# A change to a kernel

A Trainium2 kernel in Tile for eight cores. Each change is traced through the code before it is run; then its result is given, and at the end why.

## The inputs

From the reference program:

~~~python
D_MODEL = 1024
BATCH = 1
SEQ = 1024
DEPTH = 1
CHUNK = 64
Q_BLOCK = 128
SB_HEAD_DIM = 64
SB_HEADS = D_MODEL // 128
SB_WIDTH = SB_HEADS * SB_HEAD_DIM
SSM_WIDTH = D_MODEL // 2
SSM_GROUP = 16
SSM_GROUPS = SSM_WIDTH // SSM_GROUP
SSM_STATE = 64
N_MEM = 256
XA_HEADS = 4
XA_HEAD_DIM = D_MODEL // XA_HEADS
D_FF = 11 * D_MODEL // 4
CONV_WIDTH = 3
RMS_EPS = 1e-6
IN_WIDTH = 3 * SB_WIDTH + SSM_WIDTH + 2 * D_MODEL
kernel_name = "hybrid_stickbreak_s5_memxattn_convffn"
_drawn_inputs = setup_float32
def setup_float32(seed: int = 0) -> dict:
    key = jax.random.key(0)
    ks = jax.random.split(key, 32)
    L, D, G, P, C = DEPTH, D_MODEL, SSM_GROUPS, SSM_STATE, SSM_GROUP
    gain = lambda k: 1.0 + _normal(k, (L, D), 0.05)
    return {
        "x": _normal(ks[0], (BATCH, SEQ, D), 1.0),
        "mem": _normal(ks[1], (BATCH, N_MEM, D), 1.0),
        "norm_mix_pre": gain(ks[2]),
        "norm_mix_post": gain(ks[3]),
        "w_in": _normal(ks[4], (L, D, IN_WIDTH), D ** -0.5),
        "b_gate": _normal(ks[5], (L, 2 * D), 0.01),
        "ssm_a_re": -0.5 + _normal(ks[6], (L, G, P), 0.01),
        "ssm_a_im": jnp.pi * jnp.arange(P, dtype=jnp.float32)[None, None, :] + _normal(ks[7], (L, G, P), 0.01),
        "ssm_log_dt": jax.random.uniform(ks[8], (L, G), jnp.float32, math.log(1e-3), math.log(1e-1)),
        "ssm_b_re": _normal(ks[9], (L, G, P, C), (2 * C) ** -0.5),
        "ssm_b_im": _normal(ks[10], (L, G, P, C), (2 * C) ** -0.5),
        "ssm_c_re": _normal(ks[11], (L, G, C, P), (2 * P) ** -0.5),
        "ssm_c_im": _normal(ks[12], (L, G, C, P), (2 * P) ** -0.5),
        "ssm_d": _normal(ks[13], (L, SSM_WIDTH), 1.0),
        "ssm_w_glu": _normal(ks[14], (L, SSM_WIDTH, SSM_WIDTH), SSM_WIDTH ** -0.5),
        "ssm_b_glu": _normal(ks[15], (L, SSM_WIDTH), 0.01),
        "w_branch_attn": _normal(ks[16], (L, SB_WIDTH, D), SB_WIDTH ** -0.5),
        "w_branch_ssm": _normal(ks[17], (L, SSM_WIDTH, D), SSM_WIDTH ** -0.5),
        "w_out": _normal(ks[18], (L, D, D), D ** -0.5),
        "norm_xa_pre": gain(ks[19]),
        "norm_xa_post": gain(ks[20]),
        "norm_mem": gain(ks[21]),
        "xa_wq": _normal(ks[22], (L, D, D), D ** -0.5),
        "xa_wk": _normal(ks[23], (L, D, D), D ** -0.5),
        "xa_wv": _normal(ks[24], (L, D, D), D ** -0.5),
        "xa_wo": _normal(ks[25], (L, D, D), D ** -0.5),
        "norm_ffn_pre": gain(ks[26]),
        "norm_ffn_post": gain(ks[27]),
        "ffn_w_up": _normal(ks[28], (L, D, 2 * D_FF), D ** -0.5),
        "ffn_conv_w": _normal(ks[29], (L, CONV_WIDTH, 2 * D_FF), CONV_WIDTH ** -0.5),
        "ffn_conv_b": _normal(ks[30], (L, 2 * D_FF), 0.01),
        "ffn_w_down": _normal(ks[31], (L, D_FF, D), D_FF ** -0.5),
    }
def setup_float32(seed=0):
    import zlib
    import numpy as np
    out = dict(_drawn_inputs(seed))
    spreads = {}
    factors = {'b_gate': 8.0,
     'ssm_a_re': 64.0,
     'ssm_b_re': 3.708,
     'ssm_b_im': 3.676,
     'ssm_c_re': 3.647,
     'ssm_c_im': 3.682,
     'ssm_b_glu': 33.472,
     'ffn_conv_b': 7.978}
    for name, (base, spread) in spreads.items():
        noise = np.random.default_rng([zlib.crc32(name.encode()), seed]).standard_normal(out[name].shape)
        drawn = base * np.exp(spread * noise) if base else spread * noise
        out[name] = __import__('jax').numpy.asarray(drawn.astype(out[name].dtype))
    for name, factor in factors.items():
        out[name] = (out[name] * factor).astype(out[name].dtype)
    return out
def setup_inputs():
    return {k: jnp.asarray(v).astype(jnp.bfloat16) for k, v in setup_float32(0).items()}
~~~

## The kernel

This version passes the check below. Parts that the changes do not touch are left out, as marked.

~~~python
import numpy as np
import ml_dtypes
from concourse import mybir
import concourse.bass as bass
from concourse.libnrt import PhysicalAddress
from concourse.replica_groups import get_dma_mask_from_physical, logical_to_physical_core_id
AF = mybir.ActivationFunctionType
OP = mybir.AluOpType
BF = mybir.dt.bfloat16
F32 = mybir.dt.float32
AX = mybir.AxisListType
G8 = [list(range(8))]
EPS = 1e-6
MAGIC = 12582912.0
TWO_PI = 6.2831845
NT = 50 + 258
ARMS = 256
def input_shard_spec():
    a8 = ("core_a", "core_b", "hbm")
    ab = ("core_a", "core_b")
    return {
        "mem": (None, "hbm", None),
# ... lines 23 to 36 left out
def _bf16_consts():
    ident = np.eye(128, dtype=np.float32)
    kk = np.arange(128)[:, None]
    cc = np.arange(128)[None, :]
    negtri = -(kk >= cc).astype(np.float32)
    negones = -np.ones((128, 128), np.float32)
    mask = np.where(kk >= cc, -30000.0, 0.0).astype(np.float32)
    return np.concatenate([ident, negtri, negones, mask], axis=1).astype(ml_dtypes.bfloat16)
# ... lines 45 to 58 left out
def kernel(tc, ins, outs):
    nc = tc.nc
    V, A, PE, GP, SP = nc.vector, nc.scalar, nc.tensor, nc.gpsimd, nc.sync
# ... lines 62 to 64 left out
    K = 1024
    zones = {"misc": [0, 25 * K], "w": [25 * K, 84 * K], "mn": [84 * K, 116 * K],
             "work": [116 * K, 207 * K + 800], "ffn": [116 * K + 11264, 207 * K], "xr": [84 * K, 100 * K], "late": [0, 0]}
    with tc.sbuf_pool(name="S", bufs=1) as S, tc.psum_pool(name="P", bufs=1) as P:
        def T(zone, name, shape, dt=BF, at=None):
            n = 1
            for s in shape[1:]:
                n *= s
            n *= 4 if dt == F32 else 2
            n = (n + 31) // 32 * 32
            if at is None:
                at = zones[zone][0]
                zones[zone][0] += n
                assert zones[zone][0] <= zones[zone][1], (zone, name, zones[zone])
            return S.tile(list(shape), dt, name=name, offset=at)
        def MM(name="mm", shape=(128, 512), dt=F32):
            return P.tile(list(shape), dt, name=name, tag="mm", bufs=4)
        def TP(name="tp"):
            return P.tile([128, 1024], BF, name=name, tag="tp", bufs=2)
        def ACC(name="acc"):
            return P.tile([128, 512], F32, name=name, tag="acc", bufs=2)
        def mm(out, l, r, s, e):
            PE.matmul(out, l, r, start=s, stop=e)
        def fill(n, src):
            ps = ACC("warm")
            for i in range(n):
                mm(ps[:], src[:, 0:128], src[:, 0:512], True, True)
        def xchg(dst, src, rearrange=None, repeat=None, **kw):
            with tc.collective(replica_groups=G8, shared_outs=[dst[:]], sems=1) as cc:
                (r_,) = cc.sems
                if rearrange is not None:
                    n = cc.remote_dma_broadcast_einops(kw.pop("dview", dst[:]), src, remote_sem=r_, rearrange=rearrange, **kw)
                else:
                    n = cc.remote_dma_broadcast_einops(kw.pop("dview", dst[:]), src, remote_sem=r_, repeat=repeat)
                cc.wait_inc(r_, n, acquire=[dst[:]])
        cb = T("misc", "cb", [128, 512])
        ident, negtri, negones, maskm = [cb[:, i * 128:(i + 1) * 128] for i in range(4)]
        vec = T("misc", "vec", [128, 16], F32)
        vec2 = T("misc", "vec2", [128, 34], F32)
        cw = T("misc", "cw", [128, 24], F32)
        small = T("misc", "small", [128, 64], F32)
        sm2 = T("misc", "sm2", [128, 12], F32)
        negh = T("misc", "negh", [128, 8], F32)
        bhalf = T("misc", "bhalf", [128, 8], F32)
        ss = T("misc", "ss", [128, 48], F32)
        rs = T("misc", "rs", [128, 48], F32)
        sq4 = T("misc", "sq4", [128, 8], F32)
        xown = T("misc", "xown", [128, 1024])
        x1 = T("misc", "x1", [128, 1024])
        x2 = T("misc", "x2", [128, 1024])
        gB = [T("misc", f"gB{i}", [128, 1024]) for i in range(3)]
        gates = T("misc", "gates", [128, 8, 2, 128])
        yall = T("misc", "yall", [128, 4, 128])
        oall = T("misc", "oall", [128, 4, 128])
        wout = T("w", "wout", [128, 8, 1024])
        wba = T("w", "wba", [128, 4, 1024])
        wbs = T("w", "wbs", [128, 4, 1024])
        wglu = T("w", "wglu", [128, 4, 512])
        wglp = T("w", "wglp", [128, 4, 4, 128])
        wup0 = zones["w"][0]
        sp = T("w", "sp", [128, 4608])
        sps = T("w", "sps", [128, 3584])
        oT = T("w", "oT", [64, 1024])
        wdn = T("w", "wdn", [128, 3, 1024], at=wup0)
        mn0 = zones["mn"][0]
        Mall = T("mn", "Mall", [128, 8, 8, 128], at=mn0)
        Nall = T("mn", "Nall", [128, 8, 1024], at=mn0 + 16 * K)
        xin = T("mn", "xin", [128, 8, 1024])
        junk = T("mn", "junk", [128, 1024])
        junk2 = T("mn", "junk2", [128, 1024])
        cf = T("mn", "cf", [128, nC])
        ph = T("mn", "ph", [128, 4, NT], F32)
        mag = T("mn", "mag", [128, 4, 50], F32)
        braw = T("mn", "braw", [128, 2, 4, 16])
        craw = T("mn", "craw", [64, 4, 64])
        work0 = zones["work"][0]
        hT = T("work", "hT", [128, 8, 1024])
        wup = T("work", "wup", [128, 8, 704], at=work0)
        rows_g = T("work", "rows_g", [8, 128])
        rows_a = T("work", "rows_a", [8, 128])
        QT = T("work", "QT", [128, 1024])
        KT = T("work", "KT", [128, 1024])
        vsb = T("work", "vsb", [128, 8, 128])
        rows_c = T("work", "rows_c", [34, 128])
        rows_b = T("work", "rows_b", [4, 768])
        wi = T("work", "wi", [128, 8, 4, 64])
        wg = T("work", "wg", [128, 8, 2, 128])
        dtl = T("work", "dtl", [128, 4])
        memt = T("mn", "memt", [128, 1024])
        zones["late"] = [zones["work"][0], zones["work"][0] + 16 * K]
        wq = T("work", "wq", [128, 8, 256])
        wk = T("work", "wk", [128, 8, 256])
        wv = T("work", "wv", [128, 8, 256])
        wo = T("work", "wo", [128, 2, 1024])
        kT = T("work", "kTv", [128, 4, 128])
        def rowsrc(ap):
            return ap.rearrange("(r c) -> r c", c=128)
        w_in = ins["w_in"][0].rearrange("(k p) n -> p k n", p=128)
        xsrc = ins["x"][0].rearrange("(i p) n -> p i n", p=128)
        for lo, n in ((0, 1), (1, 1), (2, 2), (4, 2), (6, 2)):
            SP.dma_start(out=xin[:, lo:lo + n, :], in_=xsrc[:, lo:lo + n, :])
        A.dma_start(out=rows_a[0:4, :].rearrange("g (h p) -> g h p", h=2), in_=ins["ssm_a_re"][0].unsqueeze(1).to_broadcast([4, 2, 64]))
        A.dma_start(out=rows_a[4:8, :].rearrange("g (h p) -> g h p", h=2), in_=ins["ssm_a_im"][0].unsqueeze(1).to_broadcast([4, 2, 64]))
        A.dma_start(out=rows_g[:, :], in_=rowsrc(ins["norm_mix_pre"][0]))
        GP.dma_start(out=cb[:], in_=cb_d[:])
        GP.dma_start(out=dtl[:], in_=ins["ssm_log_dt"][0:1, :].to_broadcast([128, 4]))
        GP.dma_start(out=cf[:], in_=cf_d[:])
        GP.memset(negh[:], -0.5)
# ... lines 173 to 179 left out
        SP.dma_start(out=braw[0:64, 1], in_=ins["ssm_b_im"][0].rearrange("g p c -> p g c"))
        SP.dma_start(out=craw[:, 0:2, :], in_=ins["ssm_c_re"][0].rearrange("g c p -> (g c) p").unsqueeze(1).to_broadcast([64, 2, 64]))
        SP.dma_start(out=craw[:, 2:4, :], in_=ins["ssm_c_im"][0].rearrange("g c p -> (g c) p").unsqueeze(1).to_broadcast([64, 2, 64]))
        SP.dma_start(out=rows_c[30:34, :].rearrange("g (s c) -> g s c", c=16), in_=ins["ssm_d"][0].rearrange("(g c) -> g c", c=16).unsqueeze(1).to_broadcast([4, 8, 16]))
        SP.dma_start(out=rows_c[0:8, :], in_=rowsrc(ins["norm_xa_pre"][0]))
        SP.dma_start(out=rows_c[8:16, :], in_=rowsrc(ins["norm_mem"][0]))
        SP.dma_start(out=rows_c[16:24, :], in_=rowsrc(ins["norm_ffn_pre"][0]))
        SP.dma_start(out=memt[:], in_=ins["mem"][0])
        for w_, nm in ((wk, "xa_wk"), (wv, "xa_wv"), (wq, "xa_wq")):
            SP.dma_start(out=w_[:], in_=ins[nm][0].rearrange("(k p) n -> p k n", p=128))
        SP.dma_start(out=wo[:], in_=ins["xa_wo"][0].rearrange("(k p) n -> p k n", p=128))
        SP.dma_start(out=rows_c[24:28, :].rearrange("k (r a) -> k r a", a=16), in_=ins["ssm_b_glu"][0].rearrange("(r k a) -> k r a", k=4, a=16))
        SP.dma_start(out=rows_c[28:30, :], in_=ins["b_gate"][0].rearrange("(s n) -> s n", s=2)[:, bass.ds(pid * 128, 128)])
        for s in range(2):
            SP.dma_start(out=wg[:, :, s, :], in_=w_in[:, :, bass.ds(pid * 128 + 2048 + 1024 * s, 128)])
        for (w_, nm) in ((wglu, "ssm_w_glu"), (wbs, "w_branch_ssm"), (wba, "w_branch_attn")):
            src = ins[nm][0].rearrange("(r k a) n -> k r a n", r=8, k=4)
            for kt in range(4):
                SP.dma_start(out=w_[:, kt, :], in_=src[kt])
        for h in range(2):
            SP.dma_start(out=xown[64 * h:64 * h + 64, :], in_=ins["x"][0, bass.ds(pid * 64 + 512 * h, 64), :])
        SP.dma_start(out=wout[:], in_=ins["w_out"][0].rearrange("(k p) n -> p k n", p=128))
        for i, nm in enumerate(("norm_mix_post", "norm_xa_post", "norm_ffn_post")):
            SP.dma_start(out=gB[i][:], in_=ins[nm][0:1, :].to_broadcast([128, 1024]))
        cws = ins["ffn_conv_w"][0]
        cbs = ins["ffn_conv_b"][0].unsqueeze(0)
        for gv in range(2):
            c0 = 2816 * gv
            SP.dma_start(out=rows_b[0:3, 384 * gv:384 * gv + 352], in_=cws[:, bass.ds(pid * 352 + c0, 352)])
            SP.dma_start(out=rows_b[3:4, 384 * gv:384 * gv + 352], in_=cbs[:, bass.ds(pid * 352 + c0, 352)])
        def rstd(dst, src, eps=EPS):
            V.tensor_scalar(src, src, 1.0 / 1024, eps, OP.mult, OP.add)
            GP.tensor_tensor(dst, src, negh[:, 0:1], OP.pow)
        with tc.manual_schedule(engines={mybir.EngineType.Activation, mybir.EngineType.Pool}):
            with tc.manual_schedule(engines={mybir.EngineType.DVE}):
# ... lines 215 to 221 left out
                def sqx(E, i):
                    xi = xin[:, i, :]
                    if E is A:
                        A.activation(junk[:], xi, AF.Square, accum_out=ss[:, i:i + 1])
                    else:
                        V.tensor_tensor_reduce(junk2[:], xi, xi, 1.0, 0.0, OP.mult, OP.add, ss[:, i:i + 1])
                    GP.tensor_scalar(ss[:, i:i + 1], ss[:, i:i + 1], 1.0 / 1024, EPS, OP.mult, OP.add)
                    GP.tensor_tensor(rs[:, i:i + 1], ss[:, i:i + 1], negh[:, 0:1], OP.pow)
                def scx(i):
                    V.tensor_scalar(xin[:, i, :], xin[:, i, :], rs[:, i:i + 1], None, OP.mult)
                def xtrans(g, acts, after=()):
                    for kp in range(4):
                        tp = TP() if kp < 2 else P.tile([128, 1024], BF, name="tpm", tag="mm", bufs=4)
# ... lines 235 to 248 left out
                def qk(g):
                    ps = MM("qk")
                    for k in range(8):
                        mm(ps[:], wi[:, k, 0:2, :], hT[:, k, g * 512:(g + 1) * 512], k == 0, k == 7)
                    A.activation(QT[0:64, g * 512:(g + 1) * 512], ps[0:64, :], AF.Copy, scale=0.125)
                    V.tensor_copy(KT[0:64, g * 512:(g + 1) * 512], ps[64:128, :])
# ... lines 255 to 286 left out
                for g in range(4):
                    E = GP if g < 2 else V
# ... lines 289 to 307 left out
            PE.transpose(tp[:, 0:64], craw[:, 0:2, :].rearrange("p a b -> p (a b)"), ident[0:64, 0:64])
            PE.transpose(tp[:, 64:128], craw[:, 2:4, :].rearrange("p a b -> p (a b)"), ident[0:64, 0:64])
            V.tensor_copy(ct[:].rearrange("p a g c -> p (a g c)"), tp[:, 0:128])
            V.tensor_copy(cr[0:64], ct[0:64, 0])
# ... lines 312 to 321 left out
            def zmm(ps, c, kb, w, stop):
                q0 = (c + 1) * 512 - w
                diag = kb >= 4 * c
                mm(ps[:, 0:w], KT[:, kb * 128:(kb + 1) * 128], QT[:, q0:q0 + w], True, stop and not diag)
                if diag:
                    mm(ps[:, 0:128], ident, maskm, False, stop)
            for (c, kb) in order:
                off_, w = spo[c, kb]
                ps = MM("z")
                zmm(ps, c, kb, w, True)
                A.activation(sp[:, off_:off_ + w], ps[:, 0:w], AF.Softplus)
            A.activation(ph2[:], ph[:], AF.Sin, scale=TWO_PI)
# ... lines 334 to 361 left out
            V.tensor_copy(vsb[:, :, 0:64], ps[:].rearrange("p (i c) -> p i c", c=64))
            ups = ACC("ups")
            for s in range(8):
                for k in range(8):
                    mm(ups[:, s * 64:(s + 1) * 64], hT[:, k, s:1024:8], wi[:, k, 3, :], k == 0, k == 7)
            usb = T("work", "usb", [128, 4, 8, 16])
            V.tensor_copy(usb[:], ups[:].rearrange("p (s g c) -> p g s c", s=8, g=4))
            usT = T("work", "usT", [128, 4, 128])
            tp = TP()
            for g in range(4):
                PE.transpose(tp[:, g * 128:(g + 1) * 128], usb[:, g].rearrange("p s c -> p (s c)"), ident)
            V.tensor_copy(usT[:].rearrange("p a b -> p (a b)"), tp[:, 0:512])
            graw = T("xr", "graw", [128, 2, 1024])
            gsb = T("work", "gsb", [128, 8, 2, 128])
            for s in range(2):
                for g in range(2):
                    ps = MM("gps")
                    for k in range(8):
                        mm(ps[:], wg[:, k, s, :], hT[:, k, g * 512:(g + 1) * 512], k == 0, k == 7)
                    A.activation(graw[:, s, g * 512:(g + 1) * 512], ps[:], AF.Identity, scale=0.5, bias=bhalf[:, 4 + s:5 + s])
            bw = T("work", "bw", [128, 2, 4, 16], F32)
            ta = T("work", "ta", [128, 512], F32)
            tb = T("work", "tb", [128, 512], F32)
            V.tensor_scalar(cre1, tx[:, :, 48], -1.0, None, OP.add)
            V.tensor_copy(cim1, tx[:, :, 49])
# ... lines 387 to 399 left out
            tav = ta[:, 0:64].rearrange("p (g c) -> p g c", g=4)
            wreb = wre.unsqueeze(2).to_broadcast([128, 4, 16])
            wimb = wim.unsqueeze(2).to_broadcast([128, 4, 16])
            V.tensor_tensor(bw[:, 0], braw[:, 0], wreb, OP.mult)
            V.tensor_tensor(tav, braw[:, 1], wimb, OP.mult)
# ... lines 405 to 415 left out
            def outer2(E, a_, b_, dst, ca, ia, cb_, ib):
                tav4 = a_[:].rearrange("p (g m c) -> p g m c", g=4, m=8)
                tbv4 = b_[:].rearrange("p (g m c) -> p g m c", g=4, m=8)
                for (tv, c__, ti) in ((tav4, ca, ia), (tbv4, cb_, ib)):
                    E.tensor_tensor(tv, c__.unsqueeze(2).to_broadcast([128, 4, 8, 16]),
                                    tx[:, :, 8 * ti:8 * ti + 8].unsqueeze(3).to_broadcast([128, 4, 8, 16]), OP.mult)
                E.tensor_tensor(dst, tav4, tbv4, OP.add)
            outer2(V, ta, tb, blp[:, :, 0:8, :], bw[:, 0], 1, bw[:, 1], 2)
# ... lines 424 to 426 left out
            blT = T("work", "blT", [128, 8, 128])
            tp = TP()
            for g in range(4):
                PE.transpose(tp[:, g * 128:(g + 1) * 128], blp[:, g, 0:8, :].rearrange("p m c -> p (m c)"), ident)
                PE.transpose(tp[:, (4 + g) * 128:(5 + g) * 128], bl2[:, g].rearrange("p m c -> p (m c)"), ident)
            V.tensor_copy(blT[:].rearrange("p a b -> p (a b)"), tp[:])
            tsb = T("work", "tsb", [128, 4, 128])
            ps = MM("Tps")
            for g in range(4):
                for t in range(8):
                    mm(ps[:, g * 128 + t * 16:g * 128 + t * 16 + 16],
                       blp[:, g, 7 - t:15 - t, :].rearrange("p m c -> p (m c)"), cr[:, g, :], True, True)
            dcf = vec2[:, 30:34]
            for g in range(4):
                V.scalar_tensor_tensor(tsb[:, g, :], ident, dcf[:, g:g + 1], ps[:, g * 128:(g + 1) * 128], OP.mult, OP.add)
            vps, wps = MM("vps"), MM("wps")
            for g in range(4):
                mm(vps[:, g * 128:(g + 1) * 128], blT[:, g, :], usT[:, g, :], True, True)
                mm(wps[:, g * 128:(g + 1) * 128], blT[:, 4 + g, :], usT[:, g, :], True, True)
            za = ta[:].rearrange("p (g j) -> p g j", g=4)
            zb = tb[:].rearrange("p (g j) -> p g j", g=4)
# ... lines 448 to 452 left out
            for g in range(4):
                V.tensor_tensor_scan(zz[:, g, 1:129], r8[:, g:g + 1].to_broadcast([128, 128]), za[:, g, :], 0.0, OP.mult, OP.add)
            zc = T("work", "zc", [128, 4, 128])
            zs = T("work", "zs", [128, 4, 128])
            V.tensor_tensor(zc[:], zz[:, :, 0:128], tri[:, :, 50:178], OP.mult)
            V.tensor_tensor(zs[:], zz[:, :, 0:128], tri[:, :, 179:307], OP.mult)
            yps = MM("yps")
            for g in range(4):
                o = yps[:, g * 128:(g + 1) * 128]
                mm(o, usT[:, g, :], tsb[:, g, :], True, False)
                mm(o, zc[:, g, :], g1[:, g].rearrange("p t c -> p (t c)"), False, False)
                mm(o, zs[:, g, :], g2[:, g].rearrange("p t c -> p (t c)"), False, True)
            ysb = T("work", "ysb", [128, 512], F32)
            V.tensor_scalar(ysb[:], yps[:], 0.5, None, OP.mult)
            V.tensor_tensor(ta[:], ysb[:], ysb[:], OP.mult)
            V.tensor_scalar(ta[:], ta[:], 4 * 0.044715, 1.0, OP.mult, OP.add)
            V.tensor_tensor(ta[:], ta[:], ysb[:], OP.mult)
            mT = T("work", "mT", [128, 8, 128])
            tp = TP()
            for k in range(8):
                PE.transpose(tp[:, k * 128:(k + 1) * 128], memt[:, k * 128:(k + 1) * 128], ident)
            V.tensor_tensor(mT[:], tp[:].rearrange("p (k t) -> p k t", k=8), g_mem.unsqueeze(2).to_broadcast([128, 8, 128]), OP.mult)
            for kt in range(4):
                GP.tensor_copy(wglp[:, kt].rearrange("p k (r a) -> p k r a", a=16), wglu[:, kt, :].rearrange("p (r k a) -> p k r a", k=4, a=16))
            for gv in range(2):
                SP.dma_start(out=wup[:, :, gv * 352:gv * 352 + 352],
                             in_=ins["ffn_w_up"][0].rearrange("(k p) n -> p k n", p=128)[:, :, bass.ds(pid * 352 + 2816 * gv, 352)])
            wt = [T("xr", f"wt{i}", [128, 512]) for i in range(2)]
            yg = T("xr", "yg", [128, 8, 4, 16])
            yT = T("xr", "yT", [64, 1024])
            pat = dict(rearrange="R (k a) (S f) -> S R a k f", sizes=dict(a=16))
            gyo = tc.collective(replica_groups=G8, shared_outs=[gates[:], yall[:], oall[:]], sems=3)
            cc = gyo.__enter__()
            oTv = oT[:].rearrange("p (r h i) -> p h r i", h=2, i=64)
            for c in range(2):
                oacc = ACC("oacc")
                for n_, kb in enumerate(range(0, 4 * c + 4)):
                    off_, w = spo[c, kb]
                    ps = MM("z2")
                    zmm(ps, c, kb, w, False)
                    last = (c, kb) not in sso
                    mm(ps[:, 0:w], negtri, sp[:, off_:off_ + w], False, last)
                    if not last:
                        tl, so, sw = sso[c, kb]
                        mm(ps[:, w - sw:w], negones, tl[:, so:so + sw], False, True)
                    wtt = wt[n_ % 2]
                    A.activation(wtt[:, 0:w], ps[:, 0:w], AF.Exp)
                    mm(oacc[:, 512 - w:512], vsb[:, kb, :], wtt[:, 0:w], n_ == 0, kb == 4 * c + 3)
                    if c == 1 and n_ == 3:
                        for s in range(2):
                            A.activation(gsb[:, :, s, :].rearrange("p r (h i) -> p h r i", h=2),
                                         graw[:, s, :].rearrange("p (h r i) -> p h r i", h=2, i=64), AF.Tanh)
                        n_g = cc.remote_dma_broadcast_einops(gates[:].rearrange("p r s i -> p r (s i)"), gsb[:].rearrange("p r s i -> p (r s i)"),
                                                             remote_sem=cc.sems[0], rearrange="R p (S f) -> S p R f")
                    if c == 1 and n_ == 5:
                        A.activation(tb[:], ta[:], AF.Tanh, scale=2 * 0.7978845608028654)
                        for g in range(4):
                            gsl_ = slice(g * 128, (g + 1) * 128)
                            V.scalar_tensor_tensor(yg[:, :, g, :], tb[:, gsl_].rearrange("p (t c) -> p t c", t=8), 1.0,
                                                   ysb[:, gsl_].rearrange("p (t c) -> p t c", t=8), OP.add, OP.mult)
                        tp = TP()
                        for q in range(4):
                            PE.transpose(tp[:, q * 128:(q + 1) * 128], yg[:, 2 * q:2 * q + 2].rearrange("p t g c -> p (t g c)"), ident)
                        yv = yT[:].rearrange("p (r h j q t) -> p h t q r j", h=2, j=8, q=4, t=2)
                        for t_ in range(2):
                            for h in range(2):
                                V.tensor_copy(yv[:, h, t_], tp[t_ * 64:t_ * 64 + 64, 0:512].rearrange("p (q h r j) -> p h q r j", q=4, h=2, j=8)[:, h])
                        n_y = cc.remote_dma_broadcast_einops(yall[:].rearrange_multi_partition("(r a) k f -> r a k f", a=16), yT[:], remote_sem=cc.sems[1], **pat)
                V.tensor_copy(oTv[:, c], oacc[0:64, :].rearrange("p (r i) -> p r i", i=64))
            n_o = cc.remote_dma_broadcast_einops(oall[:].rearrange_multi_partition("(r a) k f -> r a k f", a=16), oT[:], remote_sem=cc.sems[2], **pat)
            cc.wait_inc(cc.sems[1], n_y, acquire=[yall[:]])
            cc.wait_inc(cc.sems[0], n_g, acquire=[gates[:]])
            cc.wait_inc(cc.sems[2], n_o, acquire=[oall[:]])
            gyo.__exit__(None, None, None)
            wqT = T("xr", "wqT", [128, 2, 8, 128])
            for e in range(2):
                tp = TP()
                for k in range(8):
                    PE.transpose(tp[:, k * 128:(k + 1) * 128], wq[:, k, e * 128:(e + 1) * 128], ident)
                V.tensor_copy(wqT[:, e].rearrange("p k d -> p (k d)"), tp[:])
            def kv(i, w_):
                ps = MM("kv")
                for e in range(2):
                    o = ps[:, e * 128:(e + 1) * 128]
                    for k in range(8):
                        mm(o, w_[:, k, e * 128:(e + 1) * 128], mT[:, k, :], k == 0, k == 7)
                V.tensor_copy(kT[:, 2 * i:2 * i + 2].rearrange("p a b -> p (a b)"), ps[:, 0:256])
            kv(0, wk)
            msl = T("work", "msl", [128, 8, 128])
            nsl = T("work", "nsl", [128, 1024])
            V.tensor_scalar(small[:, 52:60], g_xa, 1.0 / 16, None, OP.mult)
            for h in range(2):
                ps = MM("msl")
                for k4 in range(4):
                    k = 4 * h + k4
                    o = ps[:, k4 * 128:(k4 + 1) * 128]
                    mm(o, wqT[:, 0, k, :], kT[:, 0, :], True, False)
                    mm(o, wqT[:, 1, k, :], kT[:, 1, :], False, True)
                V.tensor_tensor(msl[:, 4 * h:4 * h + 4, :], ps[:].rearrange("p (k t) -> p k t", k=4),
                                small[:, 52 + 4 * h:56 + 4 * h].unsqueeze(2).to_broadcast([128, 4, 128]), OP.mult)
            mn_cc = tc.collective(replica_groups=G8, shared_outs=[Mall[:], Nall[:]], sems=2)
            cc_mn = mn_cc.__enter__()
            n_m = cc_mn.remote_dma_broadcast_einops(Mall[:].rearrange("p r k m -> p r (k m)"), msl[:].rearrange("p k m -> p (k m)"), remote_sem=cc_mn.sems[0], repeat="R p f -> S p R f")
            SP.dma_start(out=wdn[:, 0:2, :], in_=ins["ffn_w_down"][0, 0:256].rearrange("(k p) n -> p k n", p=128))
            SP.dma_start(out=wdn[0:96, 2, :], in_=ins["ffn_w_down"][0, 256:352])
            tp = TP()
            for b in range(6):
                PE.transpose(tp[:, 4 * b:4 * b + 4], rows_b[:, b * 128:(b + 1) * 128], ident[0:4, 0:4])
            V.tensor_copy(cw[:], tp[:, 0:24])
            fz = "ffn"
            th = T(fz, "th", [128, 4, 128])
            yh = T(fz, "yh", [128, 4, 128])
            osm = T(fz, "osm", [128, 4, 128])
            mgs = T(fz, "mgs", [128, 8, 128])
            mga = T(fz, "mga", [128, 8, 128])
            V.tensor_scalar(yh[:], yall[:], 0.5, None, OP.mult)
            gps_ = MM("glu")
            for b in range(4):
                for kt in range(4):
                    mm(gps_[:, b * 128:(b + 1) * 128], wglp[:, kt, b, :], yall[:, kt, :], kt == 0, kt == 3)
            kv(1, wv)
            for h in range(2):
                ps = MM("nsl")
                mm(ps[:], kT[:, 2, :], wo[:, 0, h * 512:(h + 1) * 512], True, False)
                mm(ps[:], kT[:, 3, :], wo[:, 1, h * 512:(h + 1) * 512], False, True)
                V.tensor_copy(nsl[:, h * 512:(h + 1) * 512], ps[:])
            n_n = cc_mn.remote_dma_broadcast_einops(Nall[:], nsl[:], remote_sem=cc_mn.sems[1], repeat="R p f -> S p R f")
            for b in range(4):
                A.activation(th[:, b, :], gps_[:, b * 128:(b + 1) * 128], AF.Tanh, scale=0.5, bias=bhalf[:, b:b + 1])
            for k in range(8):
                A.activation(wup[:, k, :], wup[:, k, :], AF.Copy, scale=g_ffn[:, k:k + 1])
            V.scalar_tensor_tensor(osm[:].rearrange("p a b -> p (a b)"), th[:].rearrange("p a b -> p (a b)"), 1.0,
                                   yh[:].rearrange("p a b -> p (a b)"), OP.add, OP.mult)
            for (w_, src, dst, s) in ((wbs, osm, mgs, 1), (wba, oall, mga, 0)):
                for h in range(2):
                    ps = MM("br")
                    for b in range(4):
                        for kt in range(4):
                            mm(ps[:, b * 128:(b + 1) * 128], w_[:, kt, (4 * h + b) * 128:(4 * h + b + 1) * 128],
                               src[:, kt, :], kt == 0, kt == 3)
                    sl = slice(4 * h, 4 * h + 4)
                    V.scalar_tensor_tensor(dst[:, sl, :], gates[:, sl, s, :], 1.0, ps[:].rearrange("p (b t) -> p b t", b=4), OP.add, OP.mult)
                    if s == 0:
                        V.tensor_tensor(mga[:, sl, :], mga[:, sl, :], mgs[:, sl, :], OP.add)
            jk = [T(fz, f"jk{i}", [128, 512]) for i in range(2)]
            gf = [T(fz, f"gf{i}", [128, 512]) for i in range(2)]
            def half(t, h):
                return t[:, h * 512:(h + 1) * 512]
            def tree_a(s4, t2, rows, eps):
                V.tensor_tensor(t2[rows, 0:1], s4[rows, 0:1], s4[rows, 1:2], OP.add)
                V.tensor_scalar(t2[rows, 1:2], s4[rows, 2:3], t2[rows, 0:1], eps, OP.add, OP.add)
            def tree_b(last, t2, rows, dst):
                GP.tensor_scalar(last, last, t2[rows, 1:2], None, OP.add)
                GP.tensor_tensor(dst, last, negh[rows, 0:1], OP.pow)
# ... lines 607 to 619 left out
            ALL = slice(0, 128)
            def presq(xn, si, E):
                s4, t2 = ss[:, si:si + 4], ss[:, si + 4:si + 6]
                A.activation(jk[0][:], half(xn, 0), AF.Square, scale=1.0 / 32, accum_out=s4[:, 0:1])
                if E is A:
                    A.activation(jk[1][:], half(xn, 1), AF.Square, scale=1.0 / 32, accum_out=s4[:, 1:2])
                else:
                    V.tensor_tensor_reduce(jk[1][:], half(xn, 1), half(xn, 1), 1.0 / 1024, 0.0, OP.mult, OP.add, s4[:, 1:2])
                V.tensor_scalar(t2[:, 1:2], s4[:, 0:1], EPS, None, OP.add)
                tree_b(s4[:, 1:2], t2, ALL, rs[:, si:si + 1])
                return rs[:, si:si + 1]
            macc = [MM("macc") for q in range(4)]
            for q in range(4):
                for k in range(8):
                    mm(macc[q][:, 0:256], mga[:, k, :], wout[:, k, q * 256:(q + 1) * 256], k == 0, k == 7)
            fill(7, mga[:].rearrange("p k t -> p (k t)"))
            post(macc, xown, gB[0], x1, 10, eps=4 * EPS)
            h2T = T(fz, "h2T", [128, 8, 128])
            tp = TP()
            for k in range(8):
                PE.transpose(tp[:, k * 128:(k + 1) * 128], x1[:, k * 128:(k + 1) * 128], ident)
                if k == 3:
                    A.activation(h2T[:, 0:4, :].rearrange("p k t -> p (k t)"), tp[:, 0:512], AF.Copy)
            V.tensor_copy(h2T[:, 4:8, :].rearrange("p k t -> p (k t)"), tp[:, 512:1024])
            rs2 = presq(x1, 16, A)
            cc_mn.wait_inc(cc_mn.sems[0], n_m, acquire=[Mall[:]])
            pexp = T(fz, "pexp", [128, 8, 128])
            pT = T(fz, "pT", [128, 8, 128])
            nmx, nb, sm = sm2[:, 0:4], sm2[:, 4:8], sm2[:, 8:12]
            for hh_ in range(2):
                ps = MM("sc")
                for k in range(8):
                    mm(ps[:], h2T[:, k, :], Mall[:, 4 * hh_:4 * hh_ + 4, k, :], k == 0, k == 7)
                hs = slice(2 * hh_, 2 * hh_ + 2)
                V.tensor_reduce(nmx[:, hs], ps[:].rearrange("p (h m) -> p h m", h=2), AX.X, OP.max, negate=True)
                V.tensor_scalar(nb[:, hs], nmx[:, hs], rs2, None, OP.mult)
                for q in range(2):
                    hd = 2 * hh_ + q
                    A.activation(pexp[:, 2 * hd:2 * hd + 2, :].rearrange("p a b -> p (a b)"), ps[:, q * 256:(q + 1) * 256], AF.Exp,
                                 bias=nb[:, hd:hd + 1], scale=rs2, accum_out=sm[:, hd:hd + 1])
                V.reciprocal(sm[:, hs], sm[:, hs])
                for q in range(2):
                    hd = 2 * hh_ + q
                    pv = pexp[:, 2 * hd:2 * hd + 2, :].rearrange("p a b -> p (a b)")
                    V.tensor_scalar(pv, pv, sm[:, hd:hd + 1], None, OP.mult)
                tp = TP()
                for b in range(4):
                    PE.transpose(tp[:, b * 128:(b + 1) * 128], pexp[:, 4 * hh_ + b, :], ident)
                V.tensor_copy(pT[:, 4 * hh_:4 * hh_ + 4, :].rearrange("p a b -> p (a b)"), tp[:, 0:512])
            cc_mn.wait_inc(cc_mn.sems[1], n_n, acquire=[Nall[:]])
            mn_cc.__exit__(None, None, None)
            xacc = [MM("xacc") for q in range(4)]
            for q in range(4):
                for k in range(8):
                    mm(xacc[q][:, 0:256], pT[:, k, :], Nall[:, k, q * 256:(q + 1) * 256], k == 0, k == 7)
            fill(14, pT[:].rearrange("p k t -> p (k t)"))
            post(xacc, x1, gB[1], x2, 22)
            rs3 = presq(x2, 28, V)
            h3h = T(fz, "h3h", [128, 1024])
            h3T = [T(fz, f"h3T{j}", [128, 2, 128]) for j in range(4)]
            h3a = [T(fz, f"h3a{j}", [128, 8, 2, 128]) for j in range(4)]
            for h in range(2):
                V.tensor_scalar(half(h3h, h), half(x2, h), rs3, None, OP.mult)
                tp = TP()
                for k in range(4 * h, 4 * h + 4):
                    PE.transpose(tp[:, (k % 4) * 128:(k % 4 + 1) * 128], h3h[:, k * 128:(k + 1) * 128], ident)
                for j in range(2):
                    if h == 0:
# ... lines 688 to 690 left out
            fill(6, h3h[:])
            with tc.collective(replica_groups=G8, shared_outs=[h3a[j][:] for j in range(4)], sems=4) as cc:
                ns = []
                for j in range(4):
                    ns.append(cc.remote_dma_broadcast_einops(h3a[j][:].rearrange("p r e t -> p r (e t)"), h3T[j][:].rearrange("p e t -> p (e t)"),
                                                             remote_sem=cc.sems[j], repeat="R p f -> S p R f"))
                for j in range(4):
                    cc.wait_inc(cc.sems[j], ns[j], acquire=[h3a[j][:]])
            rowsb = [128, 128, 96]
            U = [T(fz, f"U{b}", [128, 1026]) for b in range(6)]
# ... lines 701 to 704 left out
            for b in range(6):
                A.activation(U[b][:, 0:2], ident[:, 0:2], AF.Copy, scale=0.0)
            A.activation(sm2[:, 0:1], U[0][:, 0:1], AF.Gelu_apprx_tanh)
            og = T("ffn", "og", [128, 8, 1024], at=mn0)
            for r in range(8):
                A.activation(og[:, r, :], gB[0][:], AF.Copy, scale=0.0)
            bo = [0, 1, 2, 3, 4, 5]
            def wcol(b):
                gv, j = divmod(b, 3)
                return gv * 352 + j * 128, rowsb[j]
            for h in range(2):
                pss = {}
                if h == 0:
                    for n_, b in enumerate(bo):
                        pss[b] = (MM("up") if n_ < 4 else ACC("upa"))[:]
                    for k in range(8):
                        for b in bo:
                            c0, m = wcol(b)
                            mm(pss[b][0:m, :], wup[:, k, c0:c0 + m], h3a[k // 2][:, :, k % 2, 0:64], k == 0, k == 7)
                for n_, b in enumerate(bo):
                    c0, m = wcol(b)
                    gv, j = divmod(b, 3)
                    if h == 1:
                        pss[b] = (P.tile([128, 512], F32, name="upt", tag="tp", bufs=2) if n_ < 2 else MM("up"))[:]
# ... lines 729 to 731 left out
                    def wc(t):
                        return cw[0:m, 4 * b + t:4 * b + t + 1]
# ... lines 734 to 747 left out
            with tc.manual_schedule(engines={mybir.EngineType.DVE, mybir.EngineType.PE}):
                fin = og[:, 0, :]
                PIECES = [[(0, 4), (4, 4)], [(0, 6), (6, 2)]]
# ... lines 751 to 753 left out
                def down(h, q, lo, n):
                    for b4 in range(lo, lo + n):
                        b = PIECES[h][q][0] + b4
                        ps = ACC("dn") if h == 1 or b < 2 else P.tile([128, 512], F32, name="dnt", tag="tp", bufs=2) if b < 4 else MM("dn")
                        for j in range(3):
                            m = rowsb[j]
                            mm(ps[:], wdn[0:m, j, b * 128:(b + 1) * 128], act[0:m, j, 512 * h:512 * h + 512], j == 0, j == 2)
                        dst = part[h][q][:, :, b4, :]
                        pv = ps[:].rearrange("p (s i) -> p s i", i=64)
                        A.activation(dst, pv, AF.Copy)
                def send(cc, h, q):
                    return cc.remote_dma_broadcast_einops(recv[h][q][:].rearrange("p r b i -> p r (b i)"), part[h][q][:].rearrange("p s b i -> p (s b i)"),
                                                          remote_sem=cc.sems[2 * h + q], rearrange="R p (S f) -> S p R f")
                fa = {}
                def presum(h, q):
                    V.tensor_tensor(recv[h][q][:, 0:4], recv[h][q][:, 0:4], recv[h][q][:, 4:8], OP.add)
                def psum(h, q, n8=(4,) * 4):
                    rows = slice(64 * h, 64 * h + 64)
                    b0, n = PIECES[h][q]
                    for b4 in range(n):
                        b = b0 + b4
                        if b % 2 == 0:
                            fa[h, b // 2] = MM("facc")
                        for r in range(n8[b4]):
                            mm(fa[h, b // 2][rows, (b % 2) * 128:(b % 2) * 128 + 128], recv[h][q][:, r, b4, :], ident, r == 0, r == n8[b4] - 1)
                def quarter(h, q):
                    rows = slice(64 * h, 64 * h + 64)
                    hh, o = divmod(q, 2)
                    si = 34 + 6 * h
                    A.activation(jk[hh][rows, o * 256:o * 256 + 256], fa[h, q][rows, 0:256], AF.Square, scale=1.0 / 32, accum_out=ss[rows, si + q:si + q + 1])
                    if q == 3:
                        s4, t2 = ss[:, si:si + 4], ss[:, si + 4:si + 6]
                        tree_a(s4, t2, rows, EPS)
                        tree_b(s4[rows, 3:4], t2, rows, rs[rows, si:si + 1])
                    V.tensor_tensor(gf[hh][rows, o * 256:o * 256 + 256], fa[h, q][rows, 0:256], gB[2][rows, q * 256:(q + 1) * 256], OP.mult)
                def final(h):
                    rows = slice(64 * h, 64 * h + 64)
                    r_ = rs[rows, 34 + 6 * h:35 + 6 * h]
                    lo, hi = slice(0, 512), slice(512, 1024)
                    V.scalar_tensor_tensor(fin[rows, lo], gf[0][rows, :], r_, x2[rows, lo], OP.mult, OP.add)
                    A.activation(gf[1][rows, :], gf[1][rows, :], AF.Copy, scale=r_)
                    V.tensor_tensor(fin[rows, hi], gf[1][rows, :], x2[rows, hi], OP.add)
                def chip_phys(arm, r):
                    base = arm.logical - arm.logical % 8
                    return logical_to_physical_core_id(base + r, arm.node_id_4) % 128
                def p2p(cc, h):
                    rows = slice(64 * h, 64 * h + 64)
                    for arm in tc.SwitchCoreId([mybir.EngineType.Pool], n=ARMS):
# ... lines 802 to 809 left out
                        if me == 0:
                            for c in range(2):
                                cc.wait_inc(cc.sems[4 + 2 * h + c], total, acquire=[og[rows, 1:8, 512 * c:512 * c + 512]])
                def store(h, c):
                    cs = slice(512 * c, 512 * c + 512)
                    SP.dma_start(out=outs[0][0, 512 * h:512 * h + 512, cs].rearrange("(r p) n -> p r n", p=64), in_=og[64 * h:64 * h + 64, :, cs])
                with tc.collective(replica_groups=G8, shared_outs=[recv[h][q][:] for h in range(2) for q in range(2)] + [og[:]], sems=8) as cc:
                    ns = {}
                    def wait(h, q):
                        cc.wait_inc(cc.sems[2 * h + q], ns[h, q], acquire=[recv[h][q][:]])
                    down(0, 0, 0, 4)
                    ns[0, 0] = send(cc, 0, 0)
# ... lines 822 to 858 left out
~~~

## The check

Each version is built for the chip and then run in the instruction-level simulator with its race detector on. The run must end, and the outputs must be finite and agree with the reference within bounds. A version can fail by a data race, a semaphore race, a deadlock, NaN or inf, wrong values, a read of memory that it has not written, or a refusal by the build. The simulator fills memory that was never written with NaN and refuses most reads of bytes that still belong to an earlier tile. Tile gives a tile its slot at its first write; tiles of one tag take their slots in the order in which the code first writes them, while other ready work may be reordered; a deadlock over slots is found when the kernel is built.

## Change 1, to the kernel above

~~~diff
--- before.py
+++ after.py
@@ -147,6 +147,7 @@
         vsb = T("work", "vsb", [128, 8, 128])
         rows_c = T("work", "rows_c", [34, 128])
         rows_b = T("work", "rows_b", [4, 768])
+        wi_at = zones["work"][0]
         wi = T("work", "wi", [128, 8, 4, 64])
         wg = T("work", "wg", [128, 8, 2, 128])
         dtl = T("work", "dtl", [128, 4])
@@ -371,7 +372,7 @@
             for g in range(4):
                 PE.transpose(tp[:, g * 128:(g + 1) * 128], usb[:, g].rearrange("p s c -> p (s c)"), ident)
             V.tensor_copy(usT[:].rearrange("p a b -> p (a b)"), tp[:, 0:512])
-            graw = T("xr", "graw", [128, 2, 1024])
+            graw = T("mn", "graw", [128, 2, 1024], at=mn0 + 16 * K)
             gsb = T("work", "gsb", [128, 8, 2, 128])
             for s in range(2):
                 for g in range(2):
@@ -477,11 +478,48 @@
             for gv in range(2):
                 SP.dma_start(out=wup[:, :, gv * 352:gv * 352 + 352],
                              in_=ins["ffn_w_up"][0].rearrange("(k p) n -> p k n", p=128)[:, :, bass.ds(pid * 352 + 2816 * gv, 352)])
-            wt = [T("xr", f"wt{i}", [128, 512]) for i in range(2)]
-            yg = T("xr", "yg", [128, 8, 4, 16])
-            yT = T("xr", "yT", [64, 1024])
+            wt = [T("mn", f"wt{i}", [128, 512]) for i in range(2)]
+            yg = T("mn", "yg", [128, 8, 4, 16])
+            yT = T("work", "yT", [64, 1024], at=wi_at)
             pat = dict(rearrange="R (k a) (S f) -> S R a k f", sizes=dict(a=16))
-            gyo = tc.collective(replica_groups=G8, shared_outs=[gates[:], yall[:], oall[:]], sems=3)
+            wqT = T("misc", "wqT", [128, 2, 8, 128])
+            msl = T("work", "msl", [128, 8, 128])
+            nsl = T("work", "nsl", [128, 1024])
+            V.tensor_scalar(small[:, 52:60], g_xa, 1.0 / 16, None, OP.mult)
+            def wqt(e):
+                tp = TP()
+                for k in range(8):
+                    PE.transpose(tp[:, k * 128:(k + 1) * 128], wq[:, k, e * 128:(e + 1) * 128], ident)
+                V.tensor_copy(wqT[:, e].rearrange("p k d -> p (k d)"), tp[:])
+            def kv(i, w_):
+                ps = MM("kv")
+                for e in range(2):
+                    o = ps[:, e * 128:(e + 1) * 128]
+                    for k in range(8):
+                        mm(o, w_[:, k, e * 128:(e + 1) * 128], mT[:, k, :], k == 0, k == 7)
+                V.tensor_copy(kT[:, 2 * i:2 * i + 2].rearrange("p a b -> p (a b)"), ps[:, 0:256])
+            def msl_half(h):
+                ps = MM("msl")
+                for k4 in range(4):
+                    k = 4 * h + k4
+                    o = ps[:, k4 * 128:(k4 + 1) * 128]
+                    mm(o, wqT[:, 0, k, :], kT[:, 0, :], True, False)
+                    mm(o, wqT[:, 1, k, :], kT[:, 1, :], False, True)
+                V.tensor_tensor(msl[:, 4 * h:4 * h + 4, :], ps[:].rearrange("p (k t) -> p k t", k=4),
+                                small[:, 52 + 4 * h:56 + 4 * h].unsqueeze(2).to_broadcast([128, 4, 128]), OP.mult)
+            def nsl_half(h):
+                ps = MM("nsl")
+                mm(ps[:], kT[:, 2, :], wo[:, 0, h * 512:(h + 1) * 512], True, False)
+                mm(ps[:], kT[:, 3, :], wo[:, 1, h * 512:(h + 1) * 512], False, True)
+                V.tensor_copy(nsl[:, h * 512:(h + 1) * 512], ps[:])
+            n_mn = {}
+            def m_send():
+                n_mn[0] = cc.remote_dma_broadcast_einops(Mall[:].rearrange("p r k m -> p r (k m)"), msl[:].rearrange("p k m -> p (k m)"), remote_sem=cc.sems[3], repeat="R p f -> S p R f")
+            def n_send():
+                n_mn[1] = cc.remote_dma_broadcast_einops(Nall[:], nsl[:], remote_sem=cc.sems[4], repeat="R p f -> S p R f")
+            side = {(0, 0): [(wqt, 0)], (0, 1): [(wqt, 1)], (0, 2): [(kv, 0, wk)], (1, 0): [(msl_half, 0)], (1, 1): [(msl_half, 1), (m_send,)],
+                    (1, 4): [(kv, 1, wv)], (1, 6): [(nsl_half, 0)], (1, 7): [(nsl_half, 1)]}
+            gyo = tc.collective(replica_groups=G8, shared_outs=[gates[:], yall[:], oall[:], Mall[:], Nall[:]], sems=5)
             cc = gyo.__enter__()
             oTv = oT[:].rearrange("p (r h i) -> p h r i", h=2, i=64)
             for c in range(2):
@@ -498,6 +536,8 @@
                     wtt = wt[n_ % 2]
                     A.activation(wtt[:, 0:w], ps[:, 0:w], AF.Exp)
                     mm(oacc[:, 512 - w:512], vsb[:, kb, :], wtt[:, 0:w], n_ == 0, kb == 4 * c + 3)
+                    for f, *a in side.get((c, n_), ()):
+                        f(*a)
                     if c == 1 and n_ == 3:
                         for s in range(2):
                             A.activation(gsb[:, :, s, :].rearrange("p r (h i) -> p h r i", h=2),
@@ -520,39 +560,10 @@
                         n_y = cc.remote_dma_broadcast_einops(yall[:].rearrange_multi_partition("(r a) k f -> r a k f", a=16), yT[:], remote_sem=cc.sems[1], **pat)
                 V.tensor_copy(oTv[:, c], oacc[0:64, :].rearrange("p (r i) -> p r i", i=64))
             n_o = cc.remote_dma_broadcast_einops(oall[:].rearrange_multi_partition("(r a) k f -> r a k f", a=16), oT[:], remote_sem=cc.sems[2], **pat)
+            n_send()
             cc.wait_inc(cc.sems[1], n_y, acquire=[yall[:]])
             cc.wait_inc(cc.sems[0], n_g, acquire=[gates[:]])
             cc.wait_inc(cc.sems[2], n_o, acquire=[oall[:]])
-            gyo.__exit__(None, None, None)
-            wqT = T("xr", "wqT", [128, 2, 8, 128])
-            for e in range(2):
-                tp = TP()
-                for k in range(8):
-                    PE.transpose(tp[:, k * 128:(k + 1) * 128], wq[:, k, e * 128:(e + 1) * 128], ident)
-                V.tensor_copy(wqT[:, e].rearrange("p k d -> p (k d)"), tp[:])
-            def kv(i, w_):
-                ps = MM("kv")
-                for e in range(2):
-                    o = ps[:, e * 128:(e + 1) * 128]
-                    for k in range(8):
-                        mm(o, w_[:, k, e * 128:(e + 1) * 128], mT[:, k, :], k == 0, k == 7)
-                V.tensor_copy(kT[:, 2 * i:2 * i + 2].rearrange("p a b -> p (a b)"), ps[:, 0:256])
-            kv(0, wk)
-            msl = T("work", "msl", [128, 8, 128])
-            nsl = T("work", "nsl", [128, 1024])
-            V.tensor_scalar(small[:, 52:60], g_xa, 1.0 / 16, None, OP.mult)
-            for h in range(2):
-                ps = MM("msl")
-                for k4 in range(4):
-                    k = 4 * h + k4
-                    o = ps[:, k4 * 128:(k4 + 1) * 128]
-                    mm(o, wqT[:, 0, k, :], kT[:, 0, :], True, False)
-                    mm(o, wqT[:, 1, k, :], kT[:, 1, :], False, True)
-                V.tensor_tensor(msl[:, 4 * h:4 * h + 4, :], ps[:].rearrange("p (k t) -> p k t", k=4),
-                                small[:, 52 + 4 * h:56 + 4 * h].unsqueeze(2).to_broadcast([128, 4, 128]), OP.mult)
-            mn_cc = tc.collective(replica_groups=G8, shared_outs=[Mall[:], Nall[:]], sems=2)
-            cc_mn = mn_cc.__enter__()
-            n_m = cc_mn.remote_dma_broadcast_einops(Mall[:].rearrange("p r k m -> p r (k m)"), msl[:].rearrange("p k m -> p (k m)"), remote_sem=cc_mn.sems[0], repeat="R p f -> S p R f")
             SP.dma_start(out=wdn[:, 0:2, :], in_=ins["ffn_w_down"][0, 0:256].rearrange("(k p) n -> p k n", p=128))
             SP.dma_start(out=wdn[0:96, 2, :], in_=ins["ffn_w_down"][0, 256:352])
             tp = TP()
@@ -570,13 +581,6 @@
             for b in range(4):
                 for kt in range(4):
                     mm(gps_[:, b * 128:(b + 1) * 128], wglp[:, kt, b, :], yall[:, kt, :], kt == 0, kt == 3)
-            kv(1, wv)
-            for h in range(2):
-                ps = MM("nsl")
-                mm(ps[:], kT[:, 2, :], wo[:, 0, h * 512:(h + 1) * 512], True, False)
-                mm(ps[:], kT[:, 3, :], wo[:, 1, h * 512:(h + 1) * 512], False, True)
-                V.tensor_copy(nsl[:, h * 512:(h + 1) * 512], ps[:])
-            n_n = cc_mn.remote_dma_broadcast_einops(Nall[:], nsl[:], remote_sem=cc_mn.sems[1], repeat="R p f -> S p R f")
             for b in range(4):
                 A.activation(th[:, b, :], gps_[:, b * 128:(b + 1) * 128], AF.Tanh, scale=0.5, bias=bhalf[:, b:b + 1])
             for k in range(8):
@@ -642,7 +646,7 @@
                     A.activation(h2T[:, 0:4, :].rearrange("p k t -> p (k t)"), tp[:, 0:512], AF.Copy)
             V.tensor_copy(h2T[:, 4:8, :].rearrange("p k t -> p (k t)"), tp[:, 512:1024])
             rs2 = presq(x1, 16, A)
-            cc_mn.wait_inc(cc_mn.sems[0], n_m, acquire=[Mall[:]])
+            cc.wait_inc(cc.sems[3], n_mn[0], acquire=[Mall[:]])
             pexp = T(fz, "pexp", [128, 8, 128])
             pT = T(fz, "pT", [128, 8, 128])
             nmx, nb, sm = sm2[:, 0:4], sm2[:, 4:8], sm2[:, 8:12]
@@ -666,8 +670,8 @@
                 for b in range(4):
                     PE.transpose(tp[:, b * 128:(b + 1) * 128], pexp[:, 4 * hh_ + b, :], ident)
                 V.tensor_copy(pT[:, 4 * hh_:4 * hh_ + 4, :].rearrange("p a b -> p (a b)"), tp[:, 0:512])
-            cc_mn.wait_inc(cc_mn.sems[1], n_n, acquire=[Nall[:]])
-            mn_cc.__exit__(None, None, None)
+            cc.wait_inc(cc.sems[4], n_mn[1], acquire=[Nall[:]])
+            gyo.__exit__(None, None, None)
             xacc = [MM("xacc") for q in range(4)]
             for q in range(4):
                 for k in range(8):
~~~

### Trace

1. Hunks, in order.
- `wi_at` records the work-zone offset of `wi`.
- `graw` (4096 B) moves from `xr` to `mn0 + 16 * K`.
- `wt0`, `wt1` and `yg` (1024 B each) move from `xr` to bumped `mn`; `yT` (2048 B) goes to `wi_at`; `wqT` (4096 B) goes to `misc`. `msl`, `nsl` and the `small[:, 52:60]` write move earlier.
- The helpers `wqt`, `kv`, `msl_half`, `nsl_half`, `m_send`, `n_send` and the table `side` are new. They use tags `tp` and `mm`.
- `gyo` now has five semaphores and also lists `Mall[:]` and `Nall[:]` in `shared_outs`.
- `side` work runs inside the attention loop, `n_send()` follows the `oT` send, and the collective `mn_cc` goes away.
- The waits on `Mall` and `Nall` become `cc.sems[3]` and `cc.sems[4]`, and `gyo.__exit__` moves behind the second.

2. Does `misc` still hold its tiles? In bytes: cb 1024, vec 64, vec2 160, cw 96, small 256, sm2 64, negh 32, bhalf 32, ss 192, rs 192, sq4 32 give 2144. Then xown, x1, x2 add 6144, gB 6144, gates 4096, yall 1024, oall 1024, for 20576. With `wqT` it is 24672 of 25600. Lines left out may allocate there, so the total is not closed, but no printed line overflows it.

3. Does `mn` hold three more tiles? xin 16384, junk and junk2 4096, ph 4928, mag 800, braw 256, craw 512, memt 2048 give 29024 plus `cf`. Adding 3072 gives 32096 plus `cf` out of 32768, so `cf` may take 672 B. `nC` is in lines left out. If it were `NT` = 308, `cf` would take 640 B padded and the sum would be 32736. The sum cannot be decided here and does not carry the verdict.

4. Does `yT` at `wi_at` meet live bytes? The bump before `wi` is 118784 + 16384 + 512 + 6144 + 256 + 1536 = 143616, and `wi` takes 4096 B. The last printed reads of `wi` are `mm(ups[...], hT[...], wi[:, k, 3, :], ...)`, before `usb`, and `yT` is first written at `c == 1 and n_ == 5`. Tile orders the two. It is 64 partitions by 2048 B, inside the old `wi`.

5. Do the helpers read data that is ready? `wqt(0)` and `wqt(1)` run at (0,0) and (0,1), `kv(0, wk)` at (0,2), `msl_half` at (1,0) and (1,1), then `m_send`. `kT[:, 0:2]` is therefore written before `mm(o, wqT[:, 0, k, :], kT[:, 0, :], True, False)`. `kv(1, wv)` at (1,4) writes `kT[:, 2:4]` before `nsl_half` at (1,6) and (1,7). For `c == 0` the trips are 0 to 3 and for `c == 1` 0 to 7, so every key fires once. `mT` is made before the loop.

6. Could the extra PSUM tiles starve a tag? `mm` has four slots. At (0,2) the ring sees z2, then kv; each is evacuated by ACT or DVE before it is needed again. `tp` has two slots, and each `wqt` tile is copied out at once. `oacc` has another tag, `acc`. In each 128-column slice a group runs from its start to its stop before the next slice starts, so a later start that clears the bank's written-bits cuts no open sum; the Trainium skill's PSUM page states that rule. Matmul operands come from SBUF, and the PSUM evacuation is on VectorE, which may read PSUM.

7. What lies under `Mall`? It spans mn0 to mn0 + 16384, where `xin` was. `xr` is empty now: graw, wt, yg, yT and wqT have all left. `xin` has been consumed into `hT`. Peers may write `Mall` from (1,1) on without meeting a printed live tile, so this half closes by the moved offsets.

8. What lies under `Nall`? It spans mn0 + 16384 to mn0 + 32768. `graw` covers mn0 + 16384 to mn0 + 20480, its first 4096 B. `wt0`, `wt1` and `yg` are bumped behind `memt`, at or above mn0 + 29024, and the zone assertion keeps them below mn0 + 32768. All four tiles lie inside `Nall`.

9. When is `Nall` offered to the other cores? `shared_outs=[gates[:], yall[:], oall[:], Mall[:], Nall[:]]` is entered by `gyo.__enter__()` before the first trip. After it come the first write of `wt0` by `A.activation(wtt[:, 0:w], ps[:, 0:w], AF.Exp)` at (0,0), the graw read by Tanh at (1,3), the `yg` writes at (1,5), and the last `wt1` read at (1,7). In the version before the change, `mn_cc.__enter__()` stood after all of these.

10. Does the local place of `n_send()` repair that? It follows the last `wt` read in this core's order, so this core does not send too early. A peer's `Nall` broadcast writes this core's bytes, and the peer's `n_send()` follows only its own `oT` send. The waits on `yall`, `gates` and `oall` are printed after it. No printed line carries "wt is dead here" to a peer after entry. The only handshake for `shared_outs` is the one that entry opens.

11. What follows if entry claims the outputs? Peers may write `Nall` once it is offered, so entry must count as the point from which its bytes belong to `Nall`. At that point `graw` is live until (1,3), so the claim waits for Tanh. The Activation engine is in manual order, and Exp at (0,0) stands before Tanh. That Exp needs bytes of `wt0`, which comes after `Nall` in the code, so it waits for `Nall` to be released. `Nall` is released after its last read, `mm(xacc[q][:, 0:256], pT[:, k, :], Nall[:, k, ...])`. That read depends on `x1`, hence on `oall`, `oT`, `oacc`, and so on the Exp at (0,0). The cycle closes: Exp, `oacc`, `oT`, `oall`, `x1`, `pT`, `xacc`, release of `Nall`, Exp.

12. What if entry claims nothing locally? Then the ready signal goes out while `graw`, `wt` and `yg` are still to be used, and a faster peer's write to `Nall` is unordered with those accesses. That is a data race instead. Either reading leaves the aliasing faulty, and no printed line shows a separate ready signal for `Nall`, delayed to the send.

13. Remaining places. Semaphores 0 to 4 are distinct, one per send, and each wait uses its own count. `cc` is rebound only after `gyo.__exit__`, first at the `h3a` collective. The late exit holds `gyo` open across `h2T` and `pexp`, whose `ffn` bytes may fall on old work tiles such as `yT`. The `post` lines in between are left out, so that overlap is not settled.

14. Weighing: the helpers, slots, PSUM groups and `Mall` close. The fault is step 8's aliasing with entry before the first `wt` write. The slot cycle of step 11 would hold on every schedule and be found at the build; the race of step 12 is the alternative. The forecast is a deadlock over the bytes of `Nall`.

Verdict before the run: it deadlocks (chance of passing: 22 in 100).

### Result

The version deadlocked.

~~~text
concourse.bass_interp.DeadlockException: Deadlock detected!
Tile Nall_130 (needed by I-844, InstRemoteDMABroadcastHostgenTriggerAnt from kernel.py::523) is waiting for a slot of tag 'offset=102400 bytes=16384 bufs=1 align_bytes=32' of pool 'S' (bufs=1); live tiles on the bytes of that tag's free slots: graw_643.
Tile wdn_128 (needed by I-1036, InstDMACopy from kernel.py::567) is waiting for a slot of tag 'offset=66560 bytes=6144 bufs=1 align_bytes=32' of pool 'S' (bufs=1); live tiles on the bytes of that tag's free slots: sp_125.
Tile z2_914 (needed by I-915, InstMatmult from kernel.py::87) is waiting for a slot of tag 'mm' of pool 'P' (bufs=4); all of that tag's slots are held by z2_847, z2_864, z2_881, z2_906.
If the tiles on a line above must be live at the same time, raise bufs= for their tag or give some of them another tag.
If tiles on the same bytes must be live at the same time, give one of them other bytes, for example with offset= or a larger ring window.
Core 0, ins I-845, InstRegisterAlu from kernel.py::523 deadlocked waiting for instruction I-844, InstRemoteDMABroadcastHostgenTriggerAnt from kernel.py::523 to start in instruction I-845
Core 0, ins I-852, InstActivation from kernel.py::537 deadlocked waiting for instruction I-844, InstRemoteDMABroadcastHostgenTriggerAnt from kernel.py::523 to start in instruction I-852
Core 0, ins I-853, InstMatmult from kernel.py::87 deadlocked waiting for instruction I-852, InstActivation from kernel.py::537 to complete in instruction I-853
Core 0, ins I-869, InstActivation from kernel.py::537 deadlocked waiting for instruction I-852, InstActivation from kernel.py::537 to start in instruction I-869
Core 0, ins I-869, InstActivation from kernel.py::537 deadlocked waiting for instruction I-844, InstRemoteDMABroadcastHostgenTriggerAnt from kernel.py::523 to start in instruction I-869
[cut]
~~~

## Trying a fix

Step 11's cycle: I-844 at line 523 is `gyo.__enter__()`, claiming `Nall_130` at 102400 while `graw_643` is live; I-852, the Exp at 537, precedes Tanh and waits for I-844. `graw`, `wt` and `yg` need bytes outside `Nall`; the spent `wi` and `wg` supply them.

~~~diff
--- before.py
+++ after.py
@@ -373,5 +373,5 @@
                 PE.transpose(tp[:, g * 128:(g + 1) * 128], usb[:, g].rearrange("p s c -> p (s c)"), ident)
             V.tensor_copy(usT[:].rearrange("p a b -> p (a b)"), tp[:, 0:512])
-            graw = T("mn", "graw", [128, 2, 1024], at=mn0 + 16 * K)
+            graw = T("work", "graw", [128, 2, 1024], at=wi_at)
             gsb = T("work", "gsb", [128, 8, 2, 128])
             for s in range(2):
@@ -479,6 +479,6 @@
                 SP.dma_start(out=wup[:, :, gv * 352:gv * 352 + 352],
                              in_=ins["ffn_w_up"][0].rearrange("(k p) n -> p k n", p=128)[:, :, bass.ds(pid * 352 + 2816 * gv, 352)])
-            wt = [T("mn", f"wt{i}", [128, 512]) for i in range(2)]
-            yg = T("mn", "yg", [128, 8, 4, 16])
+            wt = [T("work", f"wt{i}", [128, 512], at=wi_at + (4 + i) * K) for i in range(2)]
+            yg = T("work", "yg", [128, 8, 4, 16], at=wi_at + 6 * K)
             yT = T("work", "yT", [64, 1024], at=wi_at)
             pat = dict(rearrange="R (k a) (S f) -> S R a k f", sizes=dict(a=16))
~~~

`graw` fills the 4096 B of `wi`, last read for `ups`; `wt` and `yg` take 3072 of the 4096 B of `wg`, last read for `graw`. `yT` reuses `graw` bytes after Tanh at (1,3). Nothing used in the loop then lies under `Nall`. Left-out tiles on these bytes, or a second fault in the late exit or the `mm` slots, remain the risk; it looks modest, since every printed use is in order. Chance of passing: 80 in 100.

The patched version passed the check.

The pass confirms that moving `graw`, `wt` and `yg` off `Nall` cures the fault; the patched version was not run on a chip. The early sends, five semaphores and late exit all stay. It gives up a little freedom: `graw` now waits for the last read of `wi`, and `yT` for Tanh. The two moves were not tested apart. By Tile's rule, moving `graw` alone would not do: `wt0` on the bytes of `Nall` would still wait for the last use of `Nall`, which depends on the Exp at (0,0).

## Why change 1 failed

The rule is that a collective's entry counts as a write of every tile in `shared_outs`, and as the first write of each one that nothing wrote before. It waits for the last use of tiles written earlier on those bytes, and a tile first written there later waits for the last use of the output. Neither wait may depend on work that itself waits on it. In change 1 the entry waits for the Tanh that reads `graw`, that Tanh stands behind the Exp at (0,0) on the Activation engine, and the Exp waits for the entry because `wt0` lies on `Nall`. Before the change `mn_cc` entered after the loop, when the last uses of `graw`, `wt` and `yg` were already issued, so tiles and output could share bytes. The patch keeps the early entry and separates the bytes instead.

On a chip. The build stops while the instructions are being ordered, so no program exists and nothing reaches a chip.

The trace in hindsight. The forecast was right. Steps 8, 9 and 11 decided it: `graw` on `Nall`, entry before the loop, and Tanh behind Exp.

The messages print the shorter of two cycles: I-852 waits for I-844 to start, and I-844 waits for `graw`. The longer one that step 11 names, through the release of `Nall`, follows from Tile's order of first writes on the same bytes; the lines kept do not print it.

Step 1 is wrong to call `kv` new: the change only moves it. The sums in steps 2, 3 and 4 recount correctly. The result settles step 12: the entry does claim locally. It also clears the `misc` doubt of step 2 and the `mn` doubt of step 3, since ordering was reached.

Step 13's overlap rested on left-out lines. The patched version keeps `gyo` open across `h2T` and `pexp`, with `yT` still at `wi_at`, and its pass clears that doubt.

To carry over. When a tile is added to a collective's `shared_outs` or its entry moves earlier, list every tile on the same bytes, since the entry trigger takes the slot of a tile that nothing wrote before, however late the send is. For a tile written before the entry, check that its remaining uses do not wait on the entry, engine order included. For a tile first written after it, check that the last use of the output does not depend on that tile.
